# A change to a kernel

A Trainium2 kernel in raw Bass. Each change is traced through the code before it is run; then its result is given, and at the end why.

## The inputs

From the reference program:

~~~python
D_MODEL = 1024
BATCH = 1
SEQ = 256
DEPTH = 1
HEAD_DIM = 64
DIL_GROUPS = ((128, 1), (512, 4), (2048, 16))
A_HEADS_PER_GROUP = 4
A_HEADS = A_HEADS_PER_GROUP * len(DIL_GROUPS)
A_OUT = A_HEADS_PER_GROUP * HEAD_DIM
B_HEADS = 4
B_V_DIM = 2 * HEAD_DIM
B_OUT = B_HEADS * B_V_DIM
C_HEADS = 4
C_OUT = C_HEADS * HEAD_DIM
IDX_HEADS = 8
IDX_DIM = 64
TOPK_MAX = 256
D_FF = 2816
NUM_BUCKETS = 32
MAX_DISTANCE = 2048
BIAS_HEADS = A_HEADS + B_HEADS + C_HEADS
Q_BLOCK = 128
RMS_EPS = 1e-6
A_QKV_COLS = 3 * A_HEADS * HEAD_DIM
B_QK_COLS = 4 * B_HEADS * HEAD_DIM
B_V_COLS = B_HEADS * B_V_DIM
C_COLS = C_HEADS * HEAD_DIM + 2 * HEAD_DIM
IDX_COLS = IDX_HEADS * IDX_DIM + IDX_DIM + IDX_HEADS
GATE_COLS = 3 * D_MODEL
N_IN = A_QKV_COLS + B_QK_COLS + B_V_COLS + C_COLS + IDX_COLS + GATE_COLS
CTX_LEN = 256
GRID_W = 64
HY_WIDTH = 512
HY_BANDS = 16
HY_EMB = 2 * HY_BANDS + 1
HY_FILTER_ORDER = 64
HY_DECAY_TARGET = 1e-2
HY_DECAY_SHORT = 0.3
HY_DECAY_LONG = 1.5
def setup_inputs(seed=0):
    out = dict(first_inputs(seed))
    for name, value in second_inputs(seed + 1).items():
        if name != "x":
            out[name + "_2"] = value
    return out
def setup_inputs(seed=0):
    import zlib
    import numpy as np
    out = dict(_drawn_inputs(seed))
    spreads = {}
    factors = {'diff_lambda': 3.464,
     'hy_conv_b_2': 3.187,
     'hy_ffn_b1_2': 4.201,
     'hy_ffn_b2_2': 2.736,
     'hy_freq_2': 7.518,
     'rw_ln_b_2': 7.163}
    for name, (base, spread) in spreads.items():
        noise = np.random.default_rng([zlib.crc32(name.encode()), seed]).standard_normal(out[name].shape)
        drawn = base * np.exp(spread * noise) if base else spread * noise
        out[name] = jnp.asarray(drawn.astype(out[name].dtype))
    for name, factor in factors.items():
        out[name] = (out[name] * factor).astype(out[name].dtype)
    return out
~~~

## The kernel

This version passes the check below. Parts that the changes do not touch are left out, as marked.

~~~python
import math
from contextlib import ExitStack
import concourse.bass as bass
import numpy as np
from concourse import mybir
P = 128
T = 256
TT = T // P
D = 1024
KC = D // P
D_FF = 2816
FC = D_FF // P
HD = 64
# ... lines 14 to 25 left out
RW_WIDTH = 512
# ... lines 27 to 41 left out
        self.src, self.first = [], {}
    def mark(self, name):
        self.first[name] = len(self.src)
# ... lines 45 to 78 left out
class Chain:
    def __init__(self, eng, sem):
        self.eng, self.sem, self.n = eng, sem, 0
    def __call__(self, ins):
        self.n += 1
        ins.then_inc(self.sem, 1)
        self.eng.wait_ge(self.sem, self.n)
    def add(self, ins):
        self.n += 1
        ins.then_inc(self.sem, 1)
    def sync(self):
        self.eng.wait_ge(self.sem, self.n)
# ... lines 91 to 141 left out
    xn, ss, ps = g.xn, g.ss, g.ps
# ... lines 143 to 181 left out
        self.nc, self.g, self.S, self.src, self.xn, self.j = nc, g, S, src, xn, j
# ... lines 183 to 201 left out
        t, half = q // 2, q % 2
# ... lines 203 to 207 left out
        t, half = q // 2, q % 2
# ... lines 209 to 227 left out
    order = [(0, 0), (1, 0), (0, 1), (1, 1)]
    def __init__(self, nc, g, S, src, gain, pair, first):
        self.nc, self.g, self.S, self.src, self.gain, self.pair, self.first = nc, g, S, src, gain, pair, first
    def quarter(self, q, k):
        t, half = self.order[q]
# ... lines 233 to 236 left out
        for q, (t, half) in enumerate(self.order):
# ... lines 238 to 244 left out
        nc, g, S = self.nc, self.g, self.S
# ... lines 246 to 258 left out
        nc, g, S = self.nc, self.g, self.S
# ... lines 260 to 271 left out
def setup_phase(nc, g, I):
    with ExitStack() as ctx:
        S = Sems(nc, ctx, "setup")
        rows = ctx.enter_context(nc.sbuf_tensor("vec_rows", [P, 2, P], F32))
        buckets = ctx.enter_context(nc.sbuf_tensor("buckets", [NUM_BUCKETS, BIAS_HEADS + DIST], F32))
        dmask = ctx.enter_context(nc.sbuf_tensor("dist_mask", [BIAS_HEADS, DIST], F32))
        wide = ctx.enter_context(nc.sbuf_tensor("wide_rows", [12, T], F32))
        dbias = g.dist_bias
        lamv = ctx.enter_context(nc.sbuf_tensor("lam_rows", [P, 4 * HD + 8], F32))
# ... lines 281 to 327 left out
            nc.tensor.transpose(g.ps[:, 1, 0:NB], rows[0:NB, 1, :], g.ident[0:NB, 0:NB]).then_inc(S["cols"], 1)
# ... lines 329 to 352 left out
        S = Sems(nc, ctx, name)
# ... lines 354 to 359 left out
        xt, ps = g.xt2, g.ps
        first = g.stream.first[name]
# ... lines 362 to 365 left out
        tiles = list(range(first, down0 + pairs))
# ... lines 367 to 496 left out
        self.nc, self.g, self.S, self.pr, self.parts, self.i0, self.n = nc, g, S, pr, parts, i0, n
# ... lines 498 to 538 left out
QT_CHUNKS = ([(A_COL + P * i, "qk_gain", 0 if i < 6 else 1) for i in range(12)]
# ... lines 540 to 543 left out
def mixer_phase(nc, g):
    with ExitStack() as ctx:
        S = Sems(nc, ctx, "mix")
        def sb(name, shape):
            return ctx.enter_context(nc.sbuf_tensor(name, shape, F32))
        pr = sb("proj", [P, TT, N_IN])
        ps = g.ps
# ... lines 551 to 553 left out
        with ExitStack() as inner:
# ... lines 555 to 574 left out
            def _(act):
                entry.act(act)
                act.wait_ge(S1["rstd"], 1)
                def copy(k):
                    wait_used(g, act, in0 + k)
                    dst, src = copy_out(k)
                    for t in range(TT):
                        ins = nc.scalar.activation(dst[:, t], src[:, t], ACT.Copy, scale=g.ss[:, 6 + t:7 + t])
                    ins.then_inc(S1["copied"], 1)
# ... lines 584 to 591 left out
def mixer_attention(nc, g, pr, gate0, n_gates):
    with ExitStack() as ctx:
        S = Sems(nc, ctx, "att")
        def sb(name, shape):
            return ctx.enter_context(nc.sbuf_tensor(name, shape, F32))
        ps = g.ps
        qt = sb("qt", [P, len(QT_CHUNKS), T])
        hs = sb("head_sums", [P, TT, 48])
        parts = [ctx.enter_context(nc.sbuf_tensor(f"gate_{part}", [P, 2, WT // 4], F32R)) for part in ("whi", "wlo")]
        gates = Gates(nc, g, S, pr, parts, gate0, n_gates)
        with ExitStack() as inner:
# ... lines 603 to 618 left out
            order = plain + [i for i in range(len(QT_CHUNKS)) if i not in plain]
# ... lines 620 to 686 left out
                    nc.vector.tensor_copy(bias_pairs[:, n], ps[:, 4 + n % 3, :]).then_inc(S1["flipped"], 1)
# ... lines 688 to 736 left out
        S = Sems(nc, ctx, "idx")
        def sb(name, shape):
            return ctx.enter_context(nc.sbuf_tensor(name, shape, F32))
        relu = sb("relu", [P, 2, 2, T])
        wix = sb("wix", [P, TT, IDX_HEADS])
        ps = g.ps
# ... lines 743 to 800 left out
        ch(nc.vector.match_replace(out=wk, in_to_replace=top[:], in_values=src, imm_value=-3e38))
# ... lines 802 to 816 left out
def softmax_units(nc, g, pr, qt, score, keep, gates):
    with ExitStack() as ctx:
        S = Sems(nc, ctx, "sm")
        def sb(name, shape):
            return ctx.enter_context(nc.sbuf_tensor(name, shape, F32))
# ... lines 822 to 825 left out
        ps, o = g.ps, g.o
# ... lines 827 to 860 left out
        def _(pe):
# ... lines 862 to 886 left out
            def outputs(i):
# ... lines 888 to 891 left out
                for j in range(n_turn[u]):
                    for kt in range(t + 1):
# ... lines 894 to 898 left out
                        first = n == 0 if joint else kt == 0
# ... lines 900 to 1034 left out
def column_product(nc, g, pe, i, bank, entry=None):
# ... lines 1036 to 1051 left out
def turn_rows(nc, g, pe, S, src, dst_name, n, bank0=0):
    q = 0
    for t in range(TT):
        for half in range(n // 4):
# ... lines 1056 to 1062 left out
def turned_place(g, dst, q, n, bank0=0):
    t, half = q // (n // 4), q % (n // 4)
    return (dst[:, 4 * half:4 * half + 4, P * t:P * t + P],
            g.ps[:, bank0 + q % 2, :].rearrange("p (k n) -> p k n", k=4))
def turned_hi(nc, g, act, S, pair, dst_name, n, bank0=0):
# ... lines 1068 to 1070 left out
def turned_lo(nc, g, dve, S, pair, dst_name, n, bank0=0):
# ... lines 1072 to 1078 left out
        S = Sems(nc, ctx, "mo")
        def sb(name, shape):
            return ctx.enter_context(nc.sbuf_tensor(name, shape, F32))
        ps, o = g.ps, g.o
# ... lines 1083 to 1261 left out
def token_product(nc, g, pe, lhs, i0, n_tiles, k0=0):
# ... lines 1263 to 1279 left out
    def sb(name, shape):
        return ctx.enter_context(nc.sbuf_tensor(name, shape, F32))
    g.ps = ctx.enter_context(nc.psum_tensor("ps", [P, 8, 512], F32))
# ... lines 1283 to 1288 left out
    g.scale, g.shift = sb("scale", [P, 3, KC]), sb("shift", [P, 3, KC])
# ... lines 1290 to 1309 left out
def first_block(nc, g, I, ctx, dump=None):
    with ExitStack() as mine:
        def sb(name, shape):
            return mine.enter_context(nc.sbuf_tensor(name, shape, F32))
# ... lines 1314 to 1344 left out
CH = 32
NCH = T // CH
PAIRS = 4
# ... lines 1348 to 1369 left out
class Modulation:
# ... lines 1371 to 1373 left out
        def sb(nm, shape, scope=ctx):
            return scope.enter_context(nc.sbuf_tensor(f"{name}_{nm}", shape, F32))
        self.nc, self.g, self.I, self.S, self.ps = nc, g, I, S, g.ps
        n, self.of, self.step_of = 0, {}, {}
# ... lines 1378 to 1382 left out
        self.csil, self.rows = sb("csil", [P, KC, 32]), sb("mod_rows", [P, 2, 256])
# ... lines 1384 to 1391 left out
        self.sums = self.inorm[0:96].rearrange("r (j p) -> r j p", j=4)
# ... lines 1393 to 1398 left out
        I, S = self.I, self.S
# ... lines 1400 to 1420 left out
        S = self.S
# ... lines 1422 to 1437 left out
        S = self.S
# ... lines 1439 to 1441 left out
    def pe(self, pe, k):
        S, ps, mm_, fz = self.S, self.ps, self.nc.tensor.matmul, self.fz
# ... lines 1444 to 1545 left out
        S, nc, g = self.S, self.nc, self.g
# ... lines 1547 to 1550 left out
        S, nc = self.S, self.nc
# ... lines 1552 to 1570 left out
    def pool(self, pool):
        S, tt = self.S, self.nc.gpsimd.tensor_tensor
        ch = Chain(pool, S["pool"])
# ... lines 1574 to 1581 left out
        S, g, ps, v, arg, k2 = self.S, self.g, self.ps, self.nc.vector, self.arg, self.k2
# ... lines 1583 to 1616 left out
        S, g, v = self.S, self.g, self.nc.vector
# ... lines 1618 to 1637 left out
def feature_product(g, nc, pe, S, i0, n_chunks, x, banks=4, after={}):
# ... lines 1639 to 1658 left out
def mix_neighbours(v, ch, dst, src, own, prev, nxt, add=None):
# ... lines 1660 to 1669 left out
class UnitKeys:
    def __init__(self, nc, g, I, S, sb, keys, banks, squares=None):
        self.nc, self.g, self.I, self.S, self.keys, self.banks = nc, g, I, S, keys, banks
        self.squares, self.norm = squares or sb("key_squares", [P, PAIRS, T]), sb("key_norm", [RW_HEADS, 2, T])
        self.sum, self.back = sb("head_sum", [P, PAIRS * RW_HEADS]), sb("head_back", [RW_HEADS, RW_WIDTH])
    def load(self, sp):
        sp.dma_start(self.sum[:], self.I["k_headsum"]).then_inc(self.S["key_consts"], 16)
# ... lines 1677 to 1713 left out
def context_phase(nc, g, I, z):
    with ExitStack() as ctx:
        S = Sems(nc, ctx, "ctx")
        def sb(name, shape):
            return ctx.enter_context(nc.sbuf_tensor(name, shape, F32))
        raw, table = sb("ctx_raw", [P, 9, T]), sb("ctx_table", [P, 1])
# ... lines 1720 to 1723 left out
        tiles = range(i0, i0 + 5)
# ... lines 1725 to 1740 left out
        def _(act):
# ... lines 1742 to 1744 left out
            def copy_out(k):
                for n in range(2 * k, min(2 * k + 2, 9)):
                    wait_feature(g, act, S, i0, n, 8)
                    nc.scalar.copy(raw[:, n, :], g.ps[:, n % 4, 0:T]).then_inc(S["fcopied"], 1)
# ... lines 1749 to 1786 left out
def project_phase(nc, g, I, z, zh, yh):
    with ExitStack() as ctx:
        S = Sems(nc, ctx, "proj2")
        def sb(name, shape):
            return ctx.enter_context(nc.sbuf_tensor("pj_" + name, shape, F32))
        raw = sb("raw", [P, 4, T])
# ... lines 1793 to 1796 left out
        ps, hs = g.ps, g.hs
        i0 = g.stream.first["w_in_2"]
        nf, banks = HYC + RWC, 3
        tiles = range(i0, i0 + nf // 2)
# ... lines 1801 to 1811 left out
        def _(pe):
            mm_ = nc.tensor.matmul
# ... lines 1814 to 1853 left out
        def _(act):
            def copy_out(k):
                for n in (2 * k, 2 * k + 1):
# ... lines 1857 to 1859 left out
                    nc.scalar.copy(raw[:, n % 4, :], ps[:, n % banks, 0:T]).then_inc(S["fcopied"], 1)
                if k == 5:
                    act.wait_ge(S["zturn"], 1)
                    for t in range(TT):
                        nc.scalar.copy(zt[:, t], ps[:, 4 + t, :]).then_inc(S["zt"], 1)
# ... lines 1865 to 1874 left out
        def _(dve):
# ... lines 1876 to 1888 left out
            def multiply(h):
                cols = slice(T * h, T * h + T)
# ... lines 1891 to 1897 left out
                v.tensor_tensor(ys[:, 2:4, cols], ys[:, 2:4, cols], cross[:, 2:4], ALU.add).then_inc(S["ys"], 1)
# ... lines 1899 to 1925 left out
def recurrence_phase(nc, g, I, z, store, ctx_only, name):
    with ExitStack() as ctx:
        def sb(n, shape):
            return ctx.enter_context(nc.sbuf_tensor(f"{name}_{n}", shape, F32))
        ar, bk = sb("ar", [P, PAIRS, 2, T]), sb("bk", [P, PAIRS, 2, T])
        tok = sb("tok", [P, 3, TT, RW_WIDTH])
        pc = sb("pc", [P, PAIRS, NCH])
        part = {"tm": sb("tm", [P, NCH, PAIRS, HD]), "rm": sb("rm", [P, NCH, PAIRS, HD])}
        if not ctx_only:
            part |= {"g1": sb("g1", [P, PAIRS, T]), "g2": sb("g2", [P, TT, RW_HEADS, P])}
# ... lines 1936 to 1940 left out
def recurrence_inputs(nc, g, I, z, ar, bk, tok, pc, store, part, st, ctx_only, name, d):
    with ExitStack() as ctx:
        S = Sems(nc, ctx, name + "i")
        def sb(nm, shape):
            return ctx.enter_context(nc.sbuf_tensor(f"{name}i_{nm}", shape, F32))
# ... lines 1946 to 1949 left out
        ps, kk = g.ps, g.kk
        turn0 = 2 if d else 6
        before = States(nc, g, S, store, part, st, ctx_only, 0) if d else None
# ... lines 1953 to 1960 left out
        first, last = (CH - 1, 0) if d else (0, CH - 1)
# ... lines 1962 to 1992 left out
        def _(act):
# ... lines 1994 to 2003 left out
            nc.scalar.activation(grown[:], cum[:], ACT.Exp, scale=DECAY).then_inc(S["exp"], 1)
            nc.scalar.activation(shrunk[:], cum[:], ACT.Exp, scale=-DECAY).then_inc(S["exp"], 1)
            nc.scalar.activation(pc[:], chunked(cum[:])[:, :, :, last], ACT.Exp, scale=DECAY).then_inc(S["exp"], 1)
            q = 0
            for j in range(d, 4):
                for t in range(TT):
                    act.wait_ge(S["tokturn"], q + 1)
                    dst = store["v"][:, t, :] if j == 0 else tok[:, j - 1, t, :]
                    nc.scalar.copy(dst, ps[:, turn0 + q % 2, :]).then_inc(S["tokcopy"], 1)
# ... lines 2013 to 2032 left out
        def _(dve):
# ... lines 2034 to 2056 left out
            dve.wait_ge(S["exp"], 1)
            ch.add(v.tensor_copy(chunked(ar[:, :, 0, :])[:, :, :, first], chunked(kk[:])[:, :, :, first]))
            v.tensor_tensor(chunked(ar[:, :, 0, :])[:, :, :, later], chunked(kk[:])[:, :, :, later],
                            chunked(grown[:])[:, :, :, sooner], ALU.mult).then_inc(S["ready"], 1)
            move_state()
            dve.wait_ge(S["exp"], 2)
            ch.sync()
            v.tensor_tensor(bk[:, :, 0, :], rated[:], shrunk[:], ALU.mult).then_inc(S["bk"], 1)
            move_state()
            dve.wait_ge(S["keys"], 1)
            ch(v.tensor_tensor(bk[:, :, 1, :], keys[:], shrunk[:], ALU.mult))
            move_state()
            dve.wait_ge(S["exp"], 3)
            dve.wait_ge(S["ready"], 2)
            v.tensor_tensor(chunked(ebk[:, 1]), chunked(bk[:, :, 1, :]), pc[:].unsqueeze(3).to_broadcast([P, PAIRS, NCH, CH]),
                            ALU.mult).then_inc(S["ready"], 1)
            if not ctx_only:
                ch(v.tensor_tensor(ar[:, :, 1, :], r, grown[:], ALU.mult))
            if d and not ctx_only:
# ... lines 2076 to 2082 stand in the diff
            return ctx.enter_context(nc.sbuf_tensor(f"{name}c_{nm}", shape, F32))
        S = Sems(nc, ctx, name + "c")
        ps, v = g.ps, nc.vector
# ... lines 2086 to 2130 stand in the diff
            def by_chunks(out, hs, left, right):
# ... lines 2132 to 2146 stand in the diff
                                for e in range(2):
# ... lines 2148 to 2154 stand in the diff
                                        mm = mm_(out[:, 64:96], bb[:, 0], a[:, 0], start=True, stop=True)
                                    elif kind == 1:
                                        mm = mm_(out[:, 64:128], bb[:, 0], a[:, 0:2], start=True, stop=True)
# ... lines 2158 to 2352 stand in the diff
        self.nc, self.g, self.S, self.store, self.part, self.st, self.ctx_only, self.d = nc, g, S, store, part, st, ctx_only, d
        self.moves = NCH if ctx_only else NCH - 1
    def chunk(self, n):
        return NCH - 1 - n if self.d else n
    def pe_step(self, pe, n):
        nc, S, st, ps, part = self.nc, self.S, self.st, self.g.ps, self.part
        k = self.chunk(n)
        pe.wait_ge(S["state"], n + 1)
        if n < self.moves:
            for pr in range(PAIRS):
                for par in range(2):
                    lo = HD * par
                    o0 = 256 * (n % 2) + pr * HD
                    mm = nc.tensor.matmul(ps[lo:lo + HD, 6, o0:o0 + HD], part["tm"][lo:lo + HD, k, pr],
                                          st[lo:lo + HD, n, pr], start=True, stop=True)
            mm.then_inc(S["moved"], 1)
        if self.ctx_only:
            return
        t, c = k // 4, k % 4
        of_t, pr_of = (t, n) if n < PAIRS else (t, n - PAIRS)
        for par in range(2):
            h = 2 * pr_of + par
            nc.tensor.matmul(ps[:, par, 256 * of_t + HD * pr_of:256 * of_t + HD * pr_of + HD], part["g2"][:, of_t, 4 * (pr_of // 2) + 2 * par + pr_of % 2],
                             self.store["v"][:, of_t, HD * h:HD * h + HD], start=n == 0, stop=False, skip_group_check=True)
        for pr in range(PAIRS):
            for par in range(2):
                lo = HD * par
                mm = nc.tensor.matmul(ps[CH * c:CH * c + CH, par, 256 * t + HD * pr:256 * t + HD * pr + HD],
                                      part["g1"][lo:lo + HD, pr, CH * k:CH * k + CH], st[lo:lo + HD, n, pr],
# ... lines 2382 to 2389 left out
    def dve_step(self, dve, n):
        dve.wait_ge(self.S["moved"], n + 1)
        dst = self.store["carry"][:, self.d] if n == NCH - 1 else self.st[:, n + 1]
        o0 = 256 * (n % 2)
        self.nc.vector.tensor_tensor(dst, self.g.ps[:, 6, o0:o0 + 256].rearrange("p (c e) -> p c e", e=HD),
                                     self.part["rm"][:, self.chunk(n)], ALU.add).then_inc(self.S["state"], 1)
# ... lines 2396 to 2407 left out
        S = Sems(nc, ctx, name + "s")
# ... lines 2409 to 2433 left out
def merge_phase(nc, g, I, z, yh, store):
    with ExitStack() as ctx:
        S = Sems(nc, ctx, "mg")
        def sb(name, shape):
            return ctx.enter_context(nc.sbuf_tensor("mg_" + name, shape, F32))
# ... lines 2439 to 2448 left out
        ps, v = g.ps, nc.vector
# ... lines 2450 to 2476 left out
        def _(pe):
            mm_ = nc.tensor.matmul
# ... lines 2479 to 2528 left out
        def _(act):
# ... lines 2530 to 2542 left out
            nc.scalar.copy(g.xt2[0][:, 0:4], yh[:]).then_inc(S["yh_hi"], 1)
# ... lines 2544 to 2546 left out
            for t in range(TT):
                nc.scalar.copy(*branch_rows(0, t)).then_inc(S["yt_hi"], 1)
            split_hi(nc, g, act, out0 + 1)
            def hi(q):
                act.wait_ge(S["mt_turned"], q + 1)
                nc.scalar.copy(*turned_mixed(0, q)).then_inc(S["mt_hi"], 1)
# ... lines 2553 to 2657 left out
def router_phase(nc, g, I, xet, mt, aff):
    with ExitStack() as ctx:
        S = Sems(nc, ctx, "rt")
        def sb(name, shape):
            return ctx.enter_context(nc.sbuf_tensor("rt_" + name, shape, F32))
        rw, iota = sb("w", [P, KC, NE]), g.iota
        st, at = sb("st", [P, TT, 4]), sb("at", [NE, T])
# ... lines 2665 to 2669 left out
        ps, v = g.ps, nc.vector
        gain, shift = g.scale[:, 2, :], g.shift[:, 2, :]
        zero = g.xquarter[:].rearrange("p a n -> p (a n)")
# ... lines 2673 to 2681 left out
        def _(pe):
# ... lines 2683 to 2702 left out
            pe.wait_ge(S["slots"], 1)
# ... lines 2704 to 2717 left out
        def _(act):
            act.wait_ge(S["turned"], 1)
            for k in range(4, 8):
                ins = nc.scalar.activation(xt[:, k], ps[:, k // 2, T * (k % 2):T * (k % 2) + T], ACT.Identity,
                                           scale=gain[:, k:k + 1], bias=shift[:, k:k + 1])
# ... lines 2723 to 2728 left out
            for t in range(TT):
                nc.scalar.copy(xn_hi[:, t], g.xn[:, t]).then_inc(S["xn_hi"], 1)
        @block.gpsimd
        def _(pool):
            nc.gpsimd.memset(zero, 0.0).then_inc(S["zeroed"], 1)
# ... lines 2734 to 2738 left out
        def _(dve):
# ... lines 2740 to 2753 left out
            v.tensor_tensor(aff[:], aff[:], st[:, :, 3:4].to_broadcast([P, TT, NE]), ALU.mult).then_inc(S["aff"], 1)
# ... lines 2755 to 2758 left out
            v.tensor_tensor(sel[:, 0], sel[:, 0], sel[:, 2], ALU.mult).then_inc(S["slots"], 1)
# ... lines 2760 to 2762 left out
            for t in range(TT):
                v.tensor_tensor(pick[:, t], mt[:, t].unsqueeze(2).to_broadcast([P, NE, CAP]),
                                iota[:].unsqueeze(1).to_broadcast([P, NE, CAP]), ALU.is_equal).then_inc(S["pick"], 1)
# ... lines 2766 to 2769 left out
def expert_phase(nc, g, I, xet, mt, aff, out_dram):
    with ExitStack() as ctx:
        S = Sems(nc, ctx, "ex")
        def sb(name, shape):
            return ctx.enter_context(nc.sbuf_tensor("ex_" + name, shape, F32))
# ... lines 2775 to 2781 left out
        ps, v = g.ps, nc.vector
# ... lines 2783 to 2788 left out
        def _(sp):
            for n in range(EX_LATE, NE * TPE, 2):
# ... lines 2791 to 2793 left out
                if n == ER:
                    sp.dma_start(post[:], g.post_dram[0:1, 1].to_broadcast([P, D])).then_inc(S["post"], 16)
# ... lines 2796 to 2800 left out
        def _(pe):
            mm_ = nc.tensor.matmul
            def expert(e):
# ... lines 2804 to 2819 left out
                for c in range(4):
                    cols = hid[:].rearrange("s (p h) -> s h p", h=4)[:, c, :]
# ... lines 2822 to 2861 left out
        def _(dve):
# ... lines 2863 to 2883 left out
            for t in range(TT):
# ... lines 2885 to 2888 left out
                bank = ps[:, 2 * t:2 * t + 2, :].rearrange("p b n -> p (b n)")
                ch(v.scalar_tensor_tensor(tmp[:, t], bank, ss[:, 4 + t:5 + t], post[:], ALU.mult, ALU.mult))
                v.tensor_tensor(g.x[:, t], g.x[:, t], tmp[:, t], ALU.add).then_inc(S["done"], 1)
def second_block(nc, g, I, out_dram, dump=None):
    with ExitStack() as ctx:
        def sb(name, shape):
            return ctx.enter_context(nc.sbuf_tensor(name, shape, F32))
# ... lines 2896 to 2936 left out
def constants_2():
# ... lines 2938 to 2942 left out
    blk16 = i // 16 == j // 16
    masks = []
# ... lines 2945 to 2949 left out
    blkmask = p[:, None] // CH == p[None, :] // CH
# ... lines 2951 to 2984 left out
    g.I = I
# ... lines 2986 to 2999 left out
    arrays, I = {}, {}
# ... lines 3001 to 3003 left out
        I[name] = nc.dram_tensor(f"in_{name}", a.shape, mybir.dt.from_np(a.dtype), kind="ExternalInput").ap()
    for name, a in (constants() | constants_2()).items():
        arrays[name] = a
        I[name] = nc.dram_tensor(name, a.shape, mybir.dt.from_np(a.dtype), kind="ExternalInput").ap()
# ... lines 3008 to 3011 left out
~~~

## The check

Each version is built for the chip and then run in the instruction-level simulator with its race detector on. The run must end, and the outputs must be finite and agree with the reference within bounds. A version can fail by a data race, a semaphore race, a deadlock, NaN or inf, wrong values, a read of memory that it has not written, or a refusal by the build. The simulator fills memory that was never written with NaN and refuses most reads of bytes that still belong to an earlier tile.

## Change 1, to the kernel above

~~~diff
--- before.py
+++ after.py
@@ -2076,7 +2076,7 @@
                 before.dve_outputs(dve)
             if not ctx_only:
                 dve.wait_ge(S["keys_kept"], 1)
-CHUNK_ROUNDS = 10
+CHUNK_ROUNDS = 13
 def recurrence_chunks(nc, g, ar, bk, tok, pc, store, part, ctx_only, name, d):
     with ExitStack() as ctx:
         def sb(nm, shape):
@@ -2086,45 +2086,57 @@
         tm, rm, vtok = part["tm"], part["rm"], store["v"]
         n_raw = 96 if ctx_only else 160
         wide = HD if ctx_only else HD + CH
-        raw = sb("raw", [P, 2, 4, 5 * CH])
-        off = sb("off", [P, 2, 4, CH])
-        spread = sb("spread", [P, 2, 2, 4, P])
-        factor = sb("factor", [P, 2, 4, CH])
-        flipped = sb("flipped", [P, 2, 3, 4, CH])
-        addend, two = sb("addend", [P, 2, 2, 4, CH]), sb("two", [P, 2, 2, 4, CH])
-        yt3 = sb("yt3", [P, 2, 4, CH])
-        f1, coupled, ftil = (sb(nm, [P, 2, 4, wide]) for nm in ("f1", "coupled", "ftil"))
-        km = coupled[:, :, :, 0:HD]
-        g2c = None if ctx_only else sb("g2c", [P, 2, 4, CH])
+        its = [(t, h4) for t in range(TT) for h4 in range(2)]
+        NQ = len(its)
+        raw = sb("raw", [P, NQ, 4, 5 * CH])
+        off = sb("off", [P, NQ, 4, CH])
+        both = sb("both", [P, NQ, 8 * P])
+        front = sb("front", [P, NQ, 12 * CH])
+        pair = sb("pair", [P, NQ, 2, 4, CH])
         eye = g.pat[:, 0:CH]
-        its = [(t, h4) for t in range(TT) for h4 in range(2)]
-        by_dve = [3, 2, 2, 2, 1, 0, 0, 1, 1 if ctx_only else 2, 1 if ctx_only else 2]
+        RAW, SPREAD, FLIPPED, TWO, LOW3, FTIL, KM = 1, 2, 4, 6, 7, 8, 9
+        G2 = KM if ctx_only else KM + 1
+        KEPT, HIGH, YT3, FACTOR, F1, COUPLED, RM = 2, 3, 6, 7, 8, 9, 10
         block = ctx.enter_context(nc.Block(no_gpsimd_drain=True))
+        def by_heads(x):
+            return x.rearrange("p (h n) -> p h n", h=4)
+        def spread(q):
+            return both[:, q].rearrange("p (k h n) -> p k h n", k=2, h=4)
+        def factor(q):
+            return by_heads(both[:, q, 0:P])
+        def coupled(q):
+            return by_heads(both[:, q, P:P + 4 * wide])
+        def ftil(q):
+            return by_heads(both[:, q, 4 * P:4 * P + 4 * wide])
+        def flipped(q):
+            return front[:, q].rearrange("p (k c j) -> p k c j", k=3, c=4)
+        def f1(q):
+            return by_heads(front[:, q, 0:4 * wide])
+        def yt3(q):
+            return pair[:, q, 0]
+        def g2c(q):
+            return pair[:, q, 1]
         def order():
-            for it in range(0, len(its), 2):
-                for r in range(CHUNK_ROUNDS):
-                    for j in range(2):
-                        yield its[it + j], r, it + j
+            for r in range(CHUNK_ROUNDS):
+                for q in range(len(its)):
+                    yield q, r
         def group(i):
             return slice(CH * i, CH * i + CH)
-        def evacuated(n, r):
-            return (n // 2) * sum(by_dve) + sum(by_dve[:r])
         def head_columns(h4, hs):
             h = 4 * h4 + 2 * (hs % 2) + hs // 2
             return slice(HD * h, HD * h + HD)
-        def bank(h4, r):
-            return 4 * h4 + 3 - r % 2
-        def spread_mask(x, n):
-            return x.rearrange("p (c j) -> p c j", c=4).unsqueeze(1).to_broadcast([P, n, 4, CH])
-        def spread_places(s, r):
+        def bank(q, r):
+            return ps[:, 2 * q + (r + 1) % 2, :]
+        def own(q):
+            return ps[:, 2 * q:2 * q + 2, :].rearrange("p e (k n) -> p (e k) n", k=2)
+        def by_chunk(q):
+            return ps[:, 2 * q:2 * q + 2, :].rearrange("p b (c n) -> p (b c) n", c=2)
+        def slots(q, r):
+            return by_heads(bank(q, r)[:, 0:4 * wide])
+        def spread_places(q, r):
             first, k0, n = {1: (0, 0, 8), 2: (P, 0, 8), 3: (P, 1, 4)}[r]
-            return (ps[:, bank(s, r), first:first + CH * n].rearrange("p (m j) -> p m j", j=CH),
-                    spread[:, s].rearrange("p k m (c j) -> p (k m) c j", c=4)[:, 4 * k0:4 * k0 + n])
-        def spread_low(s, r):
-            packed, places = spread_places(s, r)
-            n, rows = packed.shape[1], slice(0, HD)
-            mask = g.blkmask[rows, 0:HD].rearrange("p (c j) -> p c j", c=2).unsqueeze(1).to_broadcast([HD, n, 2, CH])
-            return v.tensor_tensor(places[rows, :, 0:2], packed[rows].unsqueeze(2).to_broadcast([HD, n, 2, CH]), mask, ALU.mult)
+            return (bank(q, r)[:, first:first + CH * n].rearrange("p (m j) -> p m j", j=CH),
+                    both[:, q].rearrange("p (m c j) -> p m c j", m=8, c=4)[:, 4 * k0:4 * k0 + n])
         @block.tensor
         def _(pe):
             mm_ = nc.tensor.matmul
@@ -2132,15 +2144,10 @@
                 for c in range(4):
                     mm = mm_(out[group(c), wide * hs:wide * hs + wide], left[group(c)], right[group(c)], start=True, stop=True)
                 return mm
-            for (t, h4), r, n in order():
-                s, out = h4, ps[:, bank(h4, r), :]
-                if r or n >= 2:
-                    pe.wait_ge(S[f"evacuated{h4}"], evacuated(n, r))
-                if 1 <= r <= 4:
-                    pe.wait_ge(S[f"spread_high{h4}"], 4 * (n // 2) + r)
+            for q, r in order():
+                (t, h4), out = its[q], bank(q, r)
+                by_dve, by_act = S[f"by_dve{q}"], S[f"by_act{q}"]
                 if r == 0:
-                    if n >= 2:
-                        pe.wait_ge(S[f"rm_copied{h4}"], n // 2)
                     for k in range(2):
                         for kind in range(2 if ctx_only else 3):
                             for c in range(4):
@@ -2148,7 +2155,7 @@
                                     half, pr = slice(HD * e, HD * e + HD), 2 * h4 + k
                                     tok_c = slice(P * t + CH * c, P * t + CH * c + CH)
                                     a, bb = ar[half, pr, :, tok_c], bk[half, pr, :, tok_c]
-                                    out = ps[group(c), 4 * h4 + e, 256 * k:256 * k + n_raw]
+                                    out = ps[group(c), 2 * q + e, 256 * k:256 * k + n_raw]
                                     if kind == 0:
                                         mm = mm_(out[:, 0:64], a[:, 0], bb[:, 0:2], start=True, stop=True)
                                     elif ctx_only:
@@ -2158,195 +2165,199 @@
                                     else:
                                         mm = mm_(out[:, 128:160], bb[:, 1], a[:, 1], start=True, stop=True)
                 elif r == 1:
-                    a16, b16 = raw[:, s, :, 0:CH], raw[:, s, :, 2 * CH:3 * CH]
+                    pe.wait_ge(by_dve, SPREAD)
+                    pe.wait_ge(by_act, KEPT)
+                    a16, b16 = raw[:, q, :, 0:CH], raw[:, q, :, 2 * CH:3 * CH]
                     for hs in range(4):
-                        mm_(out[group(hs), 0:P], b16[:, hs], spread[:, s, 0, hs], start=True, stop=True)
+                        mm_(out[group(hs), 0:P], b16[:, hs], spread(q)[:, 0, hs], start=True, stop=True)
                     for hs in range(4):
-                        mm_(out[group(hs), P:2 * P], a16[:, hs], spread[:, s, 1, hs], start=True, stop=True)
+                        mm_(out[group(hs), P:2 * P], a16[:, hs], spread(q)[:, 1, hs], start=True, stop=True)
                     for hs in range(4):
-                        mm = mm_(out[group(hs), 2 * P:3 * P], eye, spread[:, s, 1, hs], start=True, stop=True)
+                        mm = mm_(out[group(hs), 2 * P:3 * P], eye, spread(q)[:, 1, hs], start=True, stop=True)
                 elif r == 2:
-                    a2, b2, yt1 = flipped[:, s, 0], flipped[:, s, 1], flipped[:, s, 2]
+                    pe.wait_ge(by_dve, FLIPPED)
+                    pe.wait_ge(by_act, HIGH + 0)
+                    a2, b2, yt1 = flipped(q)[:, 0], flipped(q)[:, 1], flipped(q)[:, 2]
                     for c in range(4):
-                        mm_(out[group(c), 0:P], yt1[:, c], spread[:, s, 0, c], start=True, stop=True)
+                        mm_(out[group(c), 0:P], yt1[:, c], spread(q)[:, 0, c], start=True, stop=True)
                     for c in range(4):
-                        mm_(out[group(c), P:2 * P], a2[:, c], spread[:, s, 1, c], start=True, stop=False)
+                        mm_(out[group(c), P:2 * P], a2[:, c], spread(q)[:, 1, c], start=True, stop=False)
                     for c in range(4):
                         mm_(out[group(c), P:2 * P], eye, g.ident[:], start=False, stop=True)
                     for c in range(4):
-                        mm = mm_(out[group(c), 2 * P:3 * P], b2[:, c], spread[:, s, 0, c], start=True, stop=True)
+                        mm = mm_(out[group(c), 2 * P:3 * P], b2[:, c], spread(q)[:, 0, c], start=True, stop=True)
                 elif r == 3:
-                    y2, b4 = two[:, s, 0], two[:, s, 1]
+                    pe.wait_ge(by_dve, TWO)
+                    pe.wait_ge(by_act, HIGH + 1)
+                    y2, b4 = pair[:, q, 0], pair[:, q, 1]
                     for hs in range(4):
-                        mm_(out[group(hs), 0:P], y2[:, hs], spread[:, s, 0, hs], start=True, stop=True)
+                        mm_(out[group(hs), 0:P], y2[:, hs], spread(q)[:, 0, hs], start=True, stop=True)
                     for hs in range(4):
-                        mm_(out[group(hs), P:2 * P], b4[:, hs], spread[:, s, 1, hs], start=True, stop=False)
+                        mm_(out[group(hs), P:2 * P], b4[:, hs], spread(q)[:, 1, hs], start=True, stop=False)
                     for hs in range(4):
                         mm = mm_(out[group(hs), P:2 * P], eye, g.ident[:], start=False, stop=True)
                 elif r == 4:
+                    pe.wait_ge(by_dve, LOW3)
+                    pe.wait_ge(by_act, YT3)
                     for c in range(4):
-                        mm = mm_(out[group(c), 0:P], yt3[:, s, c], spread[:, s, 1, c], start=True, stop=True)
+                        mm = mm_(out[group(c), 0:P], yt3(q)[:, c], spread(q)[:, 1, c], start=True, stop=True)
                 elif r == 5:
+                    pe.wait_ge(by_act, FACTOR)
                     if not ctx_only:
-                        pe.wait_ge(S[f"joined{h4}"], n // 2 + 1)
+                        pe.wait_ge(S["joined"], q + 1)
                     for hs in range(4):
-                        right = tok[:, 1, t, head_columns(h4, hs)] if ctx_only else f1[:, s, hs]
-                        mm = by_chunks(out, hs, factor[:, s, hs], right)
+                        right = tok[:, 1, t, head_columns(h4, hs)] if ctx_only else f1(q)[:, hs]
+                        mm = by_chunks(out, hs, factor(q)[:, hs], right)
                 elif r == 6:
-                    pe.wait_ge(S[f"f1_copied{h4}"], n // 2 + 1)
+                    pe.wait_ge(by_act, F1)
                     for hs in range(4):
-                        mm = by_chunks(out, hs, off[:, s, hs], f1[:, s, hs])
+                        mm = by_chunks(out, hs, off[:, q, hs], f1(q)[:, hs])
                 elif r == 7:
-                    pe.wait_ge(S[f"coupled{h4}"], n // 2 + 1)
+                    pe.wait_ge(by_act, COUPLED)
                     for hs in range(4):
-                        mm = by_chunks(out, hs, factor[:, s, hs], coupled[:, s, hs])
+                        mm = by_chunks(out, hs, factor(q)[:, hs], coupled(q)[:, hs])
                 elif r == 8:
+                    pe.wait_ge(by_dve, FTIL)
                     for hs in range(4):
-                        mm = by_chunks(out, hs, raw[:, s, hs, CH:2 * CH], ftil[:, s, hs])
+                        mm = by_chunks(out, hs, raw[:, q, hs, CH:2 * CH], ftil(q)[:, hs])
                 else:
+                    if r == 9:
+                        pe.wait_ge(by_dve, G2)
+                    elif r == 11:
+                        pe.wait_ge(by_act, RM)
+                    else:
+                        pe.wait_ge(S[f"pe{q}"], r)
                     for k in range(2):
-                        for moved in (True, False):
-                            for c in range(4):
-                                for e in range(2):
-                                    hs, rows, half = 2 * e + k, group(c), slice(HD * e, HD * e + HD)
-                                    cols, out = head_columns(h4, hs), ps[half, 4 * h4 + c, :]
-                                    if moved:
-                                        mm = mm_(out[:, 96 * k:96 * k + wide], tok[rows, 0, t, cols], ftil[rows, s, hs], start=True, stop=True)
-                                    else:
-                                        mm = mm_(out[:, 192 + HD * k:192 + HD * k + HD], km[rows, s, hs], vtok[rows, t, cols],
-                                                 start=True, stop=True)
-                mm.then_inc(S[f"pe{h4}"], 1)
+                        for c in ((0, 2), (1, 3))[(r + 1) % 2]:
+                            for e in range(2):
+                                hs, rows, out = 2 * e + k, group(c), by_chunk(q)[HD * e:HD * e + HD, c]
+                                cols = head_columns(h4, hs)
+                                if r < 11:
+                                    mm = mm_(out[:, HD * k:HD * k + HD], coupled(q)[rows, hs, 0:HD], vtok[rows, t, cols], start=True, stop=True)
+                                else:
+                                    mm = mm_(out[:, 96 * k:96 * k + wide], tok[rows, 0, t, cols], ftil(q)[rows, hs], start=True, stop=True)
+                mm.then_inc(S[f"pe{q}"], 1)
             if not ctx_only:
-                pe.wait_ge(S["g2_spread"], len(its))
-        def slots(h4, r):
-            return ps[:, bank(h4, r), 0:4 * wide].rearrange("p (h n) -> p h n", h=4)
+                pe.wait_ge(S["g2_spread"], NQ)
         @block.scalar
         def _(act):
-            for (t, h4), r, n in order():
-                if r in (4, 7, 8):
+            nc.scalar.activation(pair[:, :, 1], eye.unsqueeze(1).unsqueeze(1).to_broadcast([P, NQ, 4, CH]), ACT.Copy, scale=-1.0
+                                 ).then_inc(S["minus"], 1)
+            over, edge = (slice(16, CH), CH - 1) if d else (slice(0, 16), 0)
+            for q, r in order():
+                (t, h4), done = its[q], S[f"by_act{q}"]
+                if r in (7, 8, 9, 11, 12):
                     continue
-                b, s = 4 * h4, h4
+                act.wait_ge(S[f"pe{q}"], r + 1)
                 if r == 0:
-                    act.wait_ge(S["zeros"], 1)
-                    act.wait_ge(S[f"evacuated{h4}"], evacuated(n, 0) + 1)
+                    act.wait_ge(S["zeros"], q + 1)
+                    act.wait_ge(S[f"by_dve{q}"], RAW)
                     for c in range(4):
-                        ins = nc.scalar.copy(spread[group(c), s, 1, :, group(c)], raw[group(c), s, :, 2 * CH:3 * CH])
-                    ins.then_inc(S[f"spread_high{h4}"], 1)
-                    continue
-                if r < 4:
-                    packed, places = spread_places(s, r)
-                    act.wait_ge(S[f"pe{h4}"], CHUNK_ROUNDS * (n // 2) + r + 1)
+                        ins = nc.scalar.copy(spread(q)[group(c), 1, :, group(c)], raw[group(c), q, :, 2 * CH:3 * CH])
+                    ins.then_inc(done, 1)
+                    act.wait_ge(S[f"by_dve{q}"], SPREAD)
+                    ins = nc.scalar.activation(off[:, q, :, over], own(q)[:, :, over], ACT.Copy,
+                                               scale=g.masks[:, d, 160 + edge:161 + edge])
+                elif r <= 3:
+                    packed, places = spread_places(q, r)
                     for c in (2, 3):
                         ins = nc.scalar.copy(places[group(c), :, c], packed[group(c)])
-                    ins.then_inc(S[f"spread_high{h4}"], 1)
-                    continue
-                if r == 5:
-                    act.wait_ge(S[f"pe{h4}"], CHUNK_ROUNDS * (n // 2) + 6)
-                    nc.scalar.copy(f1[:, s], slots(h4, r)).then_inc(S[f"f1_copied{h4}"], 1)
+                    if r == 3:
+                        ins.then_inc(done, 1)
+                        act.wait_ge(S[f"by_dve{q}"], LOW3)
+                        ins = nc.scalar.copy(yt3(q).rearrange("p c j -> p (c j)"), bank(q, r)[:, 0:P])
+                elif r == 4:
+                    ins = nc.scalar.copy(both[:, q, 0:P], bank(q, r)[:, 0:P])
+                elif r == 5:
+                    ins = nc.scalar.copy(front[:, q, 0:4 * wide], bank(q, r)[:, 0:4 * wide])
                 elif r == 6:
-                    act.wait_ge(S[f"pe{h4}"], CHUNK_ROUNDS * (n // 2) + 7)
-                    nc.scalar.copy(coupled[:, s], slots(h4, r)).then_inc(S[f"coupled{h4}"], 1)
+                    ins = nc.scalar.copy(both[:, q, P:P + 4 * wide], bank(q, r)[:, 0:4 * wide])
                 else:
-                    act.wait_ge(S[f"evacuated{h4}"], evacuated(n + 2, 0))
-                    nc.scalar.copy(rm[:, 4 * t:4 * t + 4, 2 * h4:2 * h4 + 2],
-                                   ps[:, b:b + 4, 192:320].rearrange("p c (k e) -> p c k e", k=2)).then_inc(S[f"rm_copied{h4}"], 1)
-            act.wait_ge(S["rm_copied0"], 2)
-            act.wait_ge(S["rm_copied1"], 2)
+                    ins = nc.scalar.copy(rm[:, 4 * t:4 * t + 4, 2 * h4:2 * h4 + 2],
+                                         by_chunk(q)[:, :, 0:P].rearrange("p c (k e) -> p c k e", k=2))
+                ins.then_inc(done, 1)
         @block.gpsimd
         def _(pool):
-            tt, copy = nc.gpsimd.tensor_tensor, nc.gpsimd.tensor_copy
-            def expand(n):
-                t, s = its[n]
-                pool.wait_ge(S[f"evacuated{s}"], evacuated(n, 1))
-                tt(addend[:, s, 0], raw[:, s, :, 0:CH], eye.unsqueeze(1).to_broadcast([P, 4, CH]), ALU.add
-                   ).then_inc(S[f"expanded{s}"], 1)
-                if not ctx_only:
-                    if n >= 2:
-                        pool.wait_ge(S[f"evacuated{s}"], evacuated(n - 2, 8))
-                    kt = tok[:, 1, t, 256 * s:256 * s + 256].rearrange("p (k e n) -> p e k n", k=2, e=2)
-                    copy(f1[:, s, :, 0:HD].rearrange("p (e k) n -> p e k n", e=2), kt)
-                    copy(f1[:, s, :, HD:wide], raw[:, s, :, 96:128]).then_inc(S[f"joined{s}"], 1)
-            def expand_g2(n):
-                t, h4 = its[n]
-                pool.wait_ge(S[f"evacuated{h4}"], evacuated(n, 9))
-                for hs in range(4):
-                    ins = tt(part["g2"][:, t, 4 * h4 + hs].rearrange("p (c j) -> p c j", c=4), g2c[:, h4, hs].unsqueeze(1).to_broadcast([P, 4, CH]),
-                             g.blkmask[:].rearrange("p (c j) -> p c j", c=4), ALU.mult)
-                ins.then_inc(S["g2_spread"], 1)
-            nc.gpsimd.memset(spread[:, :, 1], 0.0).then_inc(S["zeros"], 1)
-            expand(0)
-            expand(1)
+            tt, copy, zero = nc.gpsimd.tensor_tensor, nc.gpsimd.tensor_copy, nc.gpsimd.memset
+            for q in range(NQ):
+                zero(off[:, q], 0.0)
+                zero(both[:, q, 4 * P:8 * P], 0.0).then_inc(S["zeros"], 1)
+            def expand(q):
+                pool.wait_ge(S[f"by_dve{q}"], RAW)
+                tt(pair[:, q, 0], raw[:, q, :, 0:CH], eye.unsqueeze(1).to_broadcast([P, 4, CH]), ALU.add
+                   ).then_inc(S["expanded"], 1)
+            def join(q):
+                t, h4 = its[q]
+                pool.wait_ge(S[f"pe{q}"], 3)
+                kt = tok[:, 1, t, 256 * h4:256 * h4 + 256].rearrange("p (k e n) -> p e k n", k=2, e=2)
+                copy(f1(q)[:, :, 0:HD].rearrange("p (e k) n -> p e k n", e=2), kt)
+                copy(f1(q)[:, :, HD:wide], raw[:, q, :, 96:128]).then_inc(S["joined"], 1)
+            for q in range(NQ):
+                expand(q)
+            if not ctx_only:
+                for q in range(NQ):
+                    join(q)
             for pr in range(PAIRS):
                 tt(tm[:, :, pr], g.ident2[:].unsqueeze(1).to_broadcast([P, NCH, HD]),
                    pc[:, pr].unsqueeze(2).to_broadcast([P, NCH, HD]), ALU.mult).then_inc(S["diagonal"], 1)
             if not ctx_only:
-                expand_g2(0)
-                expand_g2(1)
-            expand(2)
-            expand(3)
-            if not ctx_only:
-                expand_g2(2)
-                expand_g2(3)
+                for q, (t, h4) in enumerate(its):
+                    pool.wait_ge(S[f"by_dve{q}"], G2)
+                    tt(part["g2"][:, t, 4 * h4:4 * h4 + 4].rearrange("p h (c j) -> p h c j", c=4),
+                       g2c(q).unsqueeze(2).to_broadcast([P, 4, 4, CH]),
+                       g.blkmask[:].rearrange("p (c j) -> p c j", c=4).unsqueeze(1).to_broadcast([P, 4, 4, CH]),
+                       ALU.mult).then_inc(S["g2_spread"], 1)
         @block.vector
         def _(dve):
-            ch = Chain(dve, S["dve"])
-            for s in range(2):
-                ch(v.tensor_scalar(addend[:, s, 1], eye.unsqueeze(1).to_broadcast([P, 4, CH]), -1.0, None, ALU.mult))
-            for (t, h4), r, n in order():
-                b, s = 4 * h4, h4
-                if not by_dve[r]:
+            def spread_low(q, r):
+                packed, places = spread_places(q, r)
+                n, rows = packed.shape[1], slice(0, HD)
+                mask = g.blkmask[rows, 0:HD].rearrange("p (c j) -> p c j", c=2).unsqueeze(1).to_broadcast([HD, n, 2, CH])
+                return v.tensor_tensor(places[rows, :, 0:2], packed[rows].unsqueeze(2).to_broadcast([HD, n, 2, CH]), mask, ALU.mult)
+            for q, r in order():
+                (t, h4), done = its[q], S[f"by_dve{q}"]
+                if r in (4, 5, 6, 9, 10, 11):
                     continue
-                dve.wait_ge(S[f"pe{h4}"], CHUNK_ROUNDS * (n // 2) + r + 1)
-                done = S[f"evacuated{h4}"]
-                flat = ps[:, bank(h4, r), :]
+                dve.wait_ge(S[f"pe{q}"], r + 1)
                 if r == 0:
-                    own = ps[:, b:b + 2, :].rearrange("p e (k n) -> p (e k) n", k=2)
-                    v.tensor_tensor(raw[:, s, :, 0:n_raw], own[:, :, 0:n_raw], g.masks[:, d, 0:n_raw].unsqueeze(1).to_broadcast([P, 4, n_raw]),
+                    v.tensor_tensor(raw[:, q, :, 0:n_raw], own(q)[:, :, 0:n_raw], g.masks[:, d, 0:n_raw].unsqueeze(1).to_broadcast([P, 4, n_raw]),
                                     ALU.mult).then_inc(done, 1)
-                    v.tensor_tensor(spread[:, s, 0].rearrange("p h (c j) -> p h c j", c=4),
-                                    own[:, :, 0:CH].unsqueeze(2).to_broadcast([P, 4, 4, CH]),
-                                    spread_mask(g.blk16[:, d], 4), ALU.mult).then_inc(done, 1)
-                    ins = v.tensor_tensor(off[:, s], own[:, :, 0:CH], g.masks[:, d, 160:192].unsqueeze(1).to_broadcast([P, 4, CH]), ALU.mult)
+                    ins = v.tensor_tensor(spread(q)[:, 0].rearrange("p h (c j) -> p h c j", c=4),
+                                          own(q)[:, :, 0:CH].unsqueeze(2).to_broadcast([P, 4, 4, CH]),
+                                          g.blk16[:, d].rearrange("p (c j) -> p c j", c=4).unsqueeze(1).to_broadcast([P, 4, 4, CH]), ALU.mult)
                 elif r == 1:
-                    spread_low(s, r).then_inc(done, 1)
-                    dve.wait_ge(S[f"spread_high{h4}"], 4 * (n // 2) + 2)
-                    ins = v.tensor_tensor(flipped[:, s], flat[:, 0:3 * P].rearrange("p (k c j) -> p k c j", k=3, c=4),
+                    spread_low(q, r).then_inc(done, 1)
+                    dve.wait_ge(S[f"by_act{q}"], HIGH)
+                    ins = v.tensor_tensor(flipped(q), bank(q, r)[:, 0:3 * P].rearrange("p (k c j) -> p k c j", k=3, c=4),
                                           g.pat[:, 64:160].rearrange("p (k j) -> p k j", k=3).unsqueeze(2).to_broadcast([P, 3, 4, CH]), ALU.add)
                 elif r == 2:
-                    dve.wait_ge(S[f"expanded{h4}"], n // 2 + 1)
-                    spread_low(s, r).then_inc(done, 1)
-                    dve.wait_ge(S[f"spread_high{h4}"], 4 * (n // 2) + 3)
-                    ins = v.tensor_tensor(two[:, s].rearrange("p k h j -> p (k h j)"), flat[:, 0:2 * P],
-                                          addend[:, s].rearrange("p k h j -> p (k h j)"), ALU.add)
+                    spread_low(q, r).then_inc(done, 1)
+                    dve.wait_ge(S[f"by_act{q}"], HIGH + 1)
+                    dve.wait_ge(S["expanded"], q + 1)
+                    dve.wait_ge(S["minus"], 1)
+                    flat = pair[:, q].rearrange("p k h j -> p (k h j)")
+                    ins = v.tensor_tensor(flat, bank(q, r)[:, 0:2 * P], flat, ALU.add)
                 elif r == 3:
-                    spread_low(s, r).then_inc(done, 1)
-                    dve.wait_ge(S[f"spread_high{h4}"], 4 * (n // 2) + 4)
-                    ins = v.tensor_copy(yt3[:, s].rearrange("p c j -> p (c j)"), flat[:, 0:P])
-                elif r == 4:
-                    ins = v.tensor_copy(factor[:, s].rearrange("p h j -> p (h j)"), flat[:, 0:P])
+                    ins = spread_low(q, r)
                 elif r == 7:
-                    ins = v.tensor_tensor(ftil[:, s], slots(h4, r), f1[:, s], ALU.add)
+                    ins = v.tensor_tensor(ftil(q), slots(q, r), f1(q), ALU.add)
                 elif r == 8:
                     kt = tok[:, 2, t, 256 * h4:256 * h4 + 256].rearrange("p (k e n) -> p e k n", k=2, e=2)
-                    ins = v.tensor_tensor(km[:, s].rearrange("p (e k) n -> p e k n", e=2),
-                                          slots(h4, r)[:, :, 0:HD].rearrange("p (e k) n -> p e k n", e=2), kt, ALU.add)
+                    ins = v.tensor_tensor(coupled(q)[:, :, 0:HD].rearrange("p (e k) n -> p e k n", e=2),
+                                          slots(q, r)[:, :, 0:HD].rearrange("p (e k) n -> p e k n", e=2), kt, ALU.add)
                     if not ctx_only:
                         ins.then_inc(done, 1)
-                        if n >= 2:
-                            dve.wait_ge(S["g2_spread"], n - 1)
-                        ins = v.tensor_tensor(g2c[:, s], slots(h4, r)[:, :, HD:wide], raw[:, s, :, 128:160], ALU.add)
+                        ins = v.tensor_tensor(g2c(q), slots(q, r)[:, :, HD:wide], raw[:, q, :, 128:160], ALU.add)
                 else:
-                    if n < 2:
-                        dve.wait_ge(S["diagonal"], PAIRS)
+                    dve.wait_ge(S["diagonal"], PAIRS)
                     part_tm = tm[:, 4 * t:4 * t + 4, 2 * h4:2 * h4 + 2]
-                    out = ps[:, b:b + 4, 0:192].rearrange("p c (k n) -> p c k n", k=2)
+                    out = by_chunk(q)[:, :, 0:192].rearrange("p c (k n) -> p c k n", k=2)
                     ins = v.tensor_tensor(part_tm, out[:, :, :, 0:HD], part_tm, ALU.add)
                     if not ctx_only:
-                        ins.then_inc(done, 1)
-                        own = slice(P * t, P * t + P)
-                        ins = v.tensor_tensor(part["g1"][:, 2 * h4:2 * h4 + 2, own].rearrange("p k (c j) -> p k c j", c=4),
-                                              ps[:, b:b + 4, 0:192].rearrange("p c (k n) -> p k c n", k=2)[:, :, :, HD:wide],
-                                              ar[:, 2 * h4:2 * h4 + 2, 1, own].rearrange("p k (c j) -> p k c j", c=4), ALU.add)
+                        own_t = slice(P * t, P * t + P)
+                        ins = v.tensor_tensor(part["g1"][:, 2 * h4:2 * h4 + 2, own_t].rearrange("p k (c j) -> p k c j", c=4),
+                                              out.rearrange("p c k n -> p k c n")[:, :, :, HD:wide],
+                                              ar[:, 2 * h4:2 * h4 + 2, 1, own_t].rearrange("p k (c j) -> p k c j", c=4), ALU.add)
                 ins.then_inc(done, 1)
 class States:
     def __init__(self, nc, g, S, store, part, st, ctx_only, d):
~~~

### Trace

1. Hunks in order.
   - `CHUNK_ROUNDS` goes from 10 to 13.
   - Per-`s` buffers (2) become per-`q` buffers (4). `both` [P,4,1024] carries spread, factor, coupled and ftil. `front` [P,4,384] carries flipped and f1. `pair` [P,4,2,4,32] carries addend, two, yt3 and g2c.
   - Count constants are added, and `order()` becomes round-major.
   - Banks become 2q and 2q+1.
   - PE: new waits, and the last products split into rounds 9 to 12.
   - ACT: makes minus eye, `off`, yt3 and factor; the closing `rm_copied` waits go.
   - Pool: zeros, expand, join, diagonal, g2.
   - DVE: takes rounds 0, 1, 2, 3, 7, 8 and 12.

2. Do the constants match the DVE increments? Round 0 gives 1 (raw) and 2 (spread). Round 1 gives 3 and 4 (flipped). Round 2 gives 5 and 6 (two). Round 3 gives 7. Round 7 gives 8. Round 8 gives 9 and, without `ctx_only`, 10. These equal RAW 1, SPREAD 2, FLIPPED 4, TWO 6, LOW3 7, FTIL 8, KM 9 and G2 10. With `ctx_only`, G2 = KM = 9.

3. ACT increments: round 0 gives 1 then 2 (`off`, KEPT); round 1 gives 3 (HIGH); round 2 gives 4; round 3 gives 5, then 6 (YT3); round 4 gives 7; round 5 gives 8; round 6 gives 9; round 10 gives 10 (RM). All agree. Only ACT increments `by_act{q}` and only DVE increments `by_dve{q}`.

4. PSUM reuse for q=0: `bank(q, r)` is `2 * q + (r + 1) % 2`.
   - Round 0 fills banks 0 and 1. Round 1 writes bank 0 after SPREAD and KEPT, the last reads of `own`.
   - Round 2 writes bank 1, also covered by those.
   - Round 3 rewrites bank 0 after TWO and HIGH+1, past FLIPPED and HIGH.
   - Round 4 rewrites bank 1 after DVE 7 and ACT 6, past round 2's reads (DVE 6, ACT 4).
   - Round 5 rewrites bank 0 after FACTOR 7, with LOW3 and YT3 already waited for.
   - Round 6 rewrites bank 1 after F1 8, past the factor copy (7). Round 7 rewrites bank 0 after COUPLED 9, past the F1 copy. Round 8 rewrites bank 1 after FTIL, past COUPLED.
   - Round 9 writes both after G2. For q=3 the banks are 6 and 7, so the four q are disjoint.

5. Can ACT and DVE meet in one bank and quadrant? In rounds 1 to 3 ACT reads `group(2)` and `group(3)` while `spread_low` reads rows 0:64, so the quadrants differ. Full-height DVE reads follow `dve.wait_ge(S[f"by_act{q}"], HIGH)` or `HIGH + 1`. ACT's full yt3 read follows LOW3, and its `own` read follows SPREAD. The Trainium skill page on PSUM allows simultaneous access in different quadrants of a bank.

6. Two row tiles in one bank, rounds 9 to 12. `by_chunk` puts chunks 0 and 1 in bank 2q, 2 and 3 in 2q+1. Round 9 takes c = 0, 2 (separate banks); round 10 takes 1, 3 after `pe.wait_ge(S[f"pe{q}"], r)` with r=10, the count after round 9. Round 12 waits for 12 likewise. Round 11 waits for RM, which follows pe 11. The PSUM page requires exactly this separation for different row tiles. In round 0, half e goes to bank 2q+e. In rounds 5 to 8, row tile c writes quadrant c only.

7. Overlays in `both`: spread[0] is 0:512, spread[1] 512:1024, factor 0:128, coupled 128:512 at wide 96, ftil 512:896. Factor is written after pe ≥ 5; the last read of spread[0] was round 3. Coupled is written after pe ≥ 7 and does not touch factor, which round 7 still reads. Ftil is written after pe ≥ 8, past round 4's read of spread[1]. KM overwrites coupled after pe ≥ 9; round 7 was its reader.

8. Overlays in `front`: flipped is last read by PE round 2, and `join` waits for pe ≥ 3. PE round 5 waits for `joined` q+1; ACT overwrites f1 after pe ≥ 6. Round 6 and DVE round 7 read the new f1. With `ctx_only` there is no join, and round 5 takes `tok`, so f1 is not read before ACT writes it.

9. Overlays in `pair`: Pool writes slot 0, ACT slot 1. DVE waits for `expanded` q+1 and `minus` 1, then adds in place over identical addresses. Yt3 overwrites y2 after pe ≥ 4. g2c overwrites b4 after pe ≥ 9.

10. Unwritten bytes? Pool zeroes spread[1] before ACT's diagonal blocks, by `zeros` q+1. DVE's masked multiply fills all of spread[0]. `off` is zeroed whole and only half its columns are written. Pool zeroes `off` first and `both` second, with only the second incrementing. Each Q7 core runs its shares in order, so when all eight finish the second, the first is finished.

11. Is the new `off` equal to the old? Rows are tokens of a, columns tokens of b. `ar` takes `grown[..., sooner]`, so row i pairs with column j < i when d=0. The off-diagonal 16-block is rows 16 to 31, columns 0 to 15, so the mask there depends on the row alone and column 0 supplies it. For d=1 the block is columns 16 to 31, with edge 31. The mask's construction is left out; this form is what the recurrence needs. A `[P,1]` scale with `ACT.Copy` already appears in the mixer.

12. Values of the last products: `coupled(q)[rows, hs, 0:HD]` times `vtok` lands at HD*k, and ACT reads 0:128 into `rm`. Round 11 writes 96*k, 192 at most out of 256, and DVE reads that. The new g2 write indexes 4*h4+hs, matching `States.pe_step`. Its shapes are [P,4,4,32] on all three operands, in SBUF, so legal memory for Pool.

13. Deadlock? Pool runs zeros, expand 0 to 3 (need RAW), join 0 to 3 (need pe 3), diagonal, g2. PE rounds 0 to 2 need no join; DVE round 2 needs expand and minus, but no join. PE round 5 needs the joins, DVE round 12 the diagonal, and the g2 writes need G2. No cycle appears.

14. Removed closing waits: ACT's own `rm_copied`. The old DVE ended with tm and g1 writes and no closing wait of its own; block end likely covers compute engines, and ACT then relies on the same. PE still waits for `g2_spread` 4, the Pool tail that `no_gpsimd_drain` leaves open. The block's closing code is left out.

15. Space: old 33792 bytes per partition, 29696 with `ctx_only`. New: 10240 + 2048 + 16384 + 6144 + 4096 = 38912. Growth is 5120 or 9216. The surrounding total cannot be formed, so some risk stays.

16. Weighing: no printed line breaks an order, a count or a value. The riskiest new access is the shared-bank chunk product in rounds 9 to 12, closed by `pe.wait_ge(S[f"pe{q}"], r)`. Remaining doubt lies in space, in the hidden mask columns and in the dropped ACT tail wait. The forecast is a pass.

Verdict before the run: it passes the check (chance of passing: 78 in 100).

### Result

The version passed the check. It also gave the right result on a Trainium2 chip.

## Why change 1 passed

A near version failed with a data race:

~~~text
PsumBankConflict: PSUM bank conflict (core 0): PE WRITE(ps) and the earlier PE WRITE(ps) both use PSUM bank 0, partitions 0-31, and nothing orders them: the earlier instruction is PE instruction #5722 and engine PE is only synchronized with PE instructions through #5673. PSUM collision: two Tensor Engine matmuls from different row tiles (stationary operands at SBUF partitions 0 and 32, tiling mode 32x64) write the same PSUM bank quadrant (partitions 0-63 and 0-63) without ordering. The PE array runs different row tiles of one tiling mode concurrently; on trn2 this is NRT error 1004 (PSUM_COLLISION) at 4 or more fp32 columns per matmul and silently wrong sums at 1-2 columns.
[cut]
~~~

From that version to this one (the hunks that bear on the fault; 2 others are left out):

~~~diff
--- before.py
+++ after.py
@@ -2077,5 +2077,5 @@
             if not ctx_only:
                 dve.wait_ge(S["keys_kept"], 1)
-CHUNK_ROUNDS = 11
+CHUNK_ROUNDS = 13
 def recurrence_chunks(nc, g, ar, bk, tok, pc, store, part, ctx_only, name, d):
     with ExitStack() as ctx:
@@ -2130,5 +2130,5 @@
         def own(q):
             return ps[:, 2 * q:2 * q + 2, :].rearrange("p e (k n) -> p (e k) n", k=2)
-        def moved(q):
+        def by_chunk(q):
             return ps[:, 2 * q:2 * q + 2, :].rearrange("p b (c n) -> p (b c) n", c=2)
         def slots(q, r):
@@ -2221,22 +2221,20 @@
                     for hs in range(4):
                         mm = by_chunks(out, hs, raw[:, q, hs, CH:2 * CH], ftil(q)[:, hs])
-                elif r == 9:
-                    pe.wait_ge(by_dve, KM)
+                else:
+                    if r == 9:
+                        pe.wait_ge(by_dve, G2)
+                    elif r == 11:
+                        pe.wait_ge(by_act, RM)
+                    else:
+                        pe.wait_ge(S[f"pe{q}"], r)
                     for k in range(2):
-                        for c in range(4):
+                        for c in ((0, 2), (1, 3))[(r + 1) % 2]:
                             for e in range(2):
-                                hs, rows, half = 2 * e + k, group(c), slice(HD * e, HD * e + HD)
-                                o0 = P * c + HD * k
-                                mm = mm_(out[half, o0:o0 + HD], coupled(q)[rows, hs, 0:HD], vtok[rows, t, head_columns(h4, hs)],
-                                         start=True, stop=True)
-                else:
-                    pe.wait_ge(by_dve, G2)
-                    pe.wait_ge(by_act, RM)
-                    for k in range(2):
-                        for c in range(4):
-                            for e in range(2):
-                                hs, rows, half = 2 * e + k, group(c), slice(HD * e, HD * e + HD)
-                                mm = mm_(moved(q)[half, c, 96 * k:96 * k + wide], tok[rows, 0, t, head_columns(h4, hs)], ftil(q)[rows, hs],
-                                         start=True, stop=True)
+                                hs, rows, out = 2 * e + k, group(c), by_chunk(q)[HD * e:HD * e + HD, c]
+                                cols = head_columns(h4, hs)
+                                if r < 11:
+                                    mm = mm_(out[:, HD * k:HD * k + HD], coupled(q)[rows, hs, 0:HD], vtok[rows, t, cols], start=True, stop=True)
+                                else:
+                                    mm = mm_(out[:, 96 * k:96 * k + wide], tok[rows, 0, t, cols], ftil(q)[rows, hs], start=True, stop=True)
                 mm.then_inc(S[f"pe{q}"], 1)
             if not ctx_only:
@@ -2246,8 +2244,8 @@
             nc.scalar.activation(pair[:, :, 1], eye.unsqueeze(1).unsqueeze(1).to_broadcast([P, NQ, 4, CH]), ACT.Copy, scale=-1.0
                                  ).then_inc(S["minus"], 1)
-            over, edge = (slice(0, 16), 0) if d else (slice(16, CH), CH - 1)
+            over, edge = (slice(16, CH), CH - 1) if d else (slice(0, 16), 0)
             for q, r in order():
                 (t, h4), done = its[q], S[f"by_act{q}"]
-                if r in (7, 8, 10):
+                if r in (7, 8, 9, 11, 12):
                     continue
                 act.wait_ge(S[f"pe{q}"], r + 1)
@@ -2277,5 +2275,5 @@
                 else:
                     ins = nc.scalar.copy(rm[:, 4 * t:4 * t + 4, 2 * h4:2 * h4 + 2],
-                                         bank(q, r).rearrange("p (c k e) -> p c k e", c=4, k=2))
+                                         by_chunk(q)[:, :, 0:P].rearrange("p c (k e) -> p c k e", k=2))
                 ins.then_inc(done, 1)
         @block.gpsimd
@@ -2314,5 +2317,5 @@
             for q, r in order():
                 (t, h4), done = its[q], S[f"by_dve{q}"]
-                if r in (4, 5, 6, 9):
+                if r in (4, 5, 6, 9, 10, 11):
                     continue
                 dve.wait_ge(S[f"pe{q}"], r + 1)
~~~

The change halves the PSUM banks each chunk group owns, so chunks 0 and 1 now share bank `2 * q` and chunks 2 and 3 share `2 * q + 1`. Each chunk is a different 32-row tile writing the same 64 partitions. The old kernel gave every chunk its own bank through `4 * h4 + c`.

What keeps it right is `for c in ((0, 2), (1, 3))[(r + 1) % 2]` with `pe.wait_ge(S[f"pe{q}"], r)`. One round puts only one row tile in a bank. Rounds 10 and 12 start after rounds 9 and 11 have completed, and round 11 waits for RM.

The near version ran `for c in range(4)` with no wait between chunks, first into the single bank `out` (q=0, round 9: bank 0), then into `moved(q)`. Its message names row tiles at partitions 0 and 32, mode 32x64, bank 0, partitions 0-63. The pair is likely chunks 0 and 1 of round 9. Round 10 had the same fault.

The rule stands in the PSUM material of the Trainium skill and in the message: different row tiles of one tiling mode may not write one bank quadrant at the same time, so issue order is not enough.

The trace in hindsight. Step 6 decided it: chunks 0 and 2 fall in separate banks, chunks 1 and 3 wait for count 10 or 12. Step 11 also checked `over, edge`, which the near version had reversed; that version stopped at the bank conflict, so the wrong values this likely gives were not compared with the reference. Step 11 rested on the unseen mask, step 14 on the left-out block closing, and step 15 could not form the total. The pass settles the space doubt, since the build accepted it, and shows no fault from the mask form or the missing ACT tail wait in the simulator; the chip result was also right.

To carry over. When a change packs matmuls with different stationary row starts into fewer PSUM banks, list row tile, tiling mode, bank and output quadrant for each, and require a completed-semaphore wait or an explicit drain between different row tiles of one tiling mode that share a bank quadrant.
